# Input projection: splitting the low part of the weight slots on VectorE instead of GpSimd, with `lo_ready` now counted by both engines

A Trainium2 kernel in raw Bass, reviewed for correctness before it was run.

## The reference

~~~python
import jax, jax.numpy as jnp
from jax import lax
import numpy as np
D_MODEL = 1024
BATCH = 1
SEQ = 512
DEPTH = 2
GRID_W = 64
CTX_LEN = 256
HEAD_DIM = 64
N_MIXERS = 4
GROUP_HEADS = D_MODEL // (N_MIXERS * HEAD_DIM)
GROUP_WIDTH = GROUP_HEADS * HEAD_DIM
KV_HEADS = GROUP_HEADS // 2
KV_WIDTH = KV_HEADS * HEAD_DIM
Q_BLOCK = 128
WINDOW = 128
ROPE_THETA = 10000.0
GLA_DK = HEAD_DIM // 2
GLA_KW = GROUP_HEADS * GLA_DK
GLA_GATE_RANK = 16
GLA_GATE_TAU = 16.0
GLA_CHUNK = 64
MLSTM_CHUNK = 64
D_FF = 4 * D_MODEL
N_MOD = 6
EPS = 1e-6
NEG = -1e30
IN_SPLITS = (GROUP_WIDTH, KV_WIDTH, KV_WIDTH,
             GROUP_WIDTH, KV_WIDTH, KV_WIDTH,
             GLA_KW, GLA_KW, GROUP_WIDTH, GROUP_WIDTH, 2 * GLA_GATE_RANK,
             GROUP_WIDTH, GROUP_WIDTH, GROUP_WIDTH, GROUP_WIDTH,
             2 * GROUP_HEADS, 2 * GROUP_HEADS)
IN_WIDTH = sum(IN_SPLITS)
kernel_name = 'hybrid_parallel_heads_dit_block'
def rms_norm(x, g):
    xf = x.astype(jnp.float32)
    y = xf * lax.rsqrt(jnp.mean(xf * xf, axis=-1, keepdims=True) + EPS)
    return (y * g.astype(jnp.float32)).astype(x.dtype)
def heads(a, dim=HEAD_DIM):
    return a.reshape(a.shape[:-1] + (-1, dim))
def _flip(a):
    return jnp.flip(a, axis=1)
def _ident(a):
    return a
def axial_rope(n_tokens):
    rows = n_tokens // GRID_W
    row = jnp.repeat(jnp.arange(rows, dtype=jnp.float32), GRID_W)
    col = jnp.tile(jnp.arange(GRID_W, dtype=jnp.float32), rows)
    n_freq = HEAD_DIM // 4
    inv = ROPE_THETA ** (-jnp.arange(n_freq, dtype=jnp.float32) / n_freq)
    ang = jnp.concatenate([row[:, None] * inv, col[:, None] * inv], axis=-1)
    return jnp.cos(ang), jnp.sin(ang)
def apply_rope(x, cos, sin):
    xf = x.astype(jnp.float32)
    x1, x2 = xf[..., 0::2], xf[..., 1::2]
    c, s = cos[:, None, :], sin[:, None, :]
    y = jnp.stack([x1 * c - x2 * s, x1 * s + x2 * c], axis=-1).reshape(x.shape)
    return y.astype(x.dtype)
def context_attention(q, k, v, sink):
    B_, L, H, d = q.shape
    G = k.shape[2]
    R = H // G
    qg = q.reshape(B_, L, G, R, d)
    s = jnp.einsum('blgrd,bmgd->bgrlm', qg, k, preferred_element_type=jnp.float32) * d ** -0.5
    if sink is not None:
        s_sink = jnp.broadcast_to(sink.astype(jnp.float32).reshape(1, G, R, 1, 1), s.shape[:-1] + (1,))
        s = jnp.concatenate([s, s_sink], axis=-1)
    w = jax.nn.softmax(s, axis=-1)[..., :L]
    o = jnp.einsum('bgrlm,bmgd->blgrd', w.astype(v.dtype), v)
    return o.reshape(B_, L, H * d)
def global_block_attention(q, k, v, k_c, v_c):
    B_, S, H, d = q.shape
    G = k.shape[2]
    R = H // G
    nb = S // Q_BLOCK
    scale = d ** -0.5
    qb = q.reshape(B_, nb, Q_BLOCK, G, R, d).transpose(1, 0, 2, 3, 4, 5)
    def one_block(qi):
        s_lat = jnp.einsum('bqgrd,bkgd->bgrqk', qi, k, preferred_element_type=jnp.float32) * scale
        s_ctx = jnp.einsum('bqgrd,bcgd->bgrqc', qi, k_c, preferred_element_type=jnp.float32) * scale
        w = jax.nn.softmax(jnp.concatenate([s_lat, s_ctx], axis=-1), axis=-1).astype(v.dtype)
        return (jnp.einsum('bgrqk,bkgd->bqgrd', w[..., :S], v)
                + jnp.einsum('bgrqc,bcgd->bqgrd', w[..., S:], v_c))
    o = lax.map(one_block, qb)
    return o.transpose(1, 0, 2, 3, 4, 5).reshape(B_, S, H * d)
def window_block_attention(q, k, v, k_c, v_c, sink):
    B_, S, H, d = q.shape
    G = k.shape[2]
    R = H // G
    L = k_c.shape[1]
    nb = S // Q_BLOCK
    scale = d ** -0.5
    pad = ((0, 0), (Q_BLOCK, Q_BLOCK), (0, 0), (0, 0))
    kp = jnp.pad(k, pad).reshape(B_, nb + 2, Q_BLOCK, G, d)
    vp = jnp.pad(v, pad).reshape(B_, nb + 2, Q_BLOCK, G, d)
    kw = jnp.concatenate([kp[:, :-2], kp[:, 1:-1], kp[:, 2:]], axis=2)
    vw = jnp.concatenate([vp[:, :-2], vp[:, 1:-1], vp[:, 2:]], axis=2)
    qb = q.reshape(B_, nb, Q_BLOCK, G, R, d)
    s_win = jnp.einsum('bnqgrd,bnkgd->bngrqk', qb, kw, preferred_element_type=jnp.float32) * scale
    qpos = jnp.arange(nb)[:, None] * Q_BLOCK + jnp.arange(Q_BLOCK)[None, :]
    kpos = jnp.arange(nb)[:, None] * Q_BLOCK - Q_BLOCK + jnp.arange(3 * Q_BLOCK)[None, :]
    ok = ((jnp.abs(qpos[:, :, None] - kpos[:, None, :]) <= WINDOW)
          & (kpos >= 0)[:, None, :] & (kpos < S)[:, None, :])
    s_win = jnp.where(ok[None, :, None, None], s_win, NEG)
    s_ctx = jnp.einsum('bnqgrd,bcgd->bngrqc', qb, k_c, preferred_element_type=jnp.float32) * scale
    s_sink = jnp.broadcast_to(sink.astype(jnp.float32).reshape(1, 1, G, R, 1, 1), s_ctx.shape[:-1] + (1,))
    w = jax.nn.softmax(jnp.concatenate([s_win, s_ctx, s_sink], axis=-1), axis=-1).astype(v.dtype)
    K3 = 3 * Q_BLOCK
    o = (jnp.einsum('bngrqk,bnkgd->bnqgrd', w[..., :K3], vw)
         + jnp.einsum('bngrqc,bcgd->bnqgrd', w[..., K3:K3 + L], v_c))
    return o.reshape(B_, S, H * d)
def gla_scan(q, k, v, log_a, state):
    B_, T, H, _ = q.shape
    dv = v.shape[-1]
    nc = T // GLA_CHUNK
    tri = jnp.tril(jnp.ones((GLA_CHUNK, GLA_CHUNK), dtype=bool))
    def chunks(a):
        return a.astype(jnp.float32).reshape(B_, nc, GLA_CHUNK, H, a.shape[-1]).transpose(1, 0, 3, 2, 4)
    def step(S, inp):
        qc, kc, vc, la = inp
        b = jnp.cumsum(la, axis=2)
        rel = jnp.where(tri[:, :, None], b[:, :, :, None, :] - b[:, :, None, :, :], -jnp.inf)
        scores = jnp.einsum('bhtd,bhsd,bhtsd->bhts', qc, kc, jnp.exp(rel))
        o = (jnp.einsum('bhts,bhsv->bhtv', scores, vc)
             + jnp.einsum('bhtd,bhdv->bhtv', qc * jnp.exp(b), S))
        b_end = b[:, :, -1:, :]
        S = (jnp.exp(b_end[:, :, 0, :])[..., None] * S
             + jnp.einsum('bhsd,bhsv->bhdv', kc * jnp.exp(b_end - b), vc))
        return S, o
    S, o = lax.scan(step, state, (chunks(q), chunks(k), chunks(v), chunks(log_a)))
    return o.transpose(1, 0, 3, 2, 4).reshape(B_, T, H, dv), S
def mlstm_scan(q, k, v, i_pre, log_f, state):
    B_, T, H, _ = q.shape
    dv = v.shape[-1]
    nc = T // MLSTM_CHUNK
    tri = jnp.tril(jnp.ones((MLSTM_CHUNK, MLSTM_CHUNK), dtype=bool))
    def chunks4(a):
        return a.astype(jnp.float32).reshape(B_, nc, MLSTM_CHUNK, H, a.shape[-1]).transpose(1, 0, 3, 2, 4)
    def chunks3(a):
        return a.astype(jnp.float32).reshape(B_, nc, MLSTM_CHUNK, H).transpose(1, 0, 3, 2)
    def step(carry, inp):
        C, n, m = carry
        qc, kc, vc, ic, fc = inp
        F = jnp.cumsum(fc, axis=-1)
        logw = jnp.where(tri, F[..., :, None] - F[..., None, :] + ic[..., None, :], -jnp.inf)
        log_inter = F + m[..., None]
        m_t = jnp.maximum(log_inter, jnp.max(logw, axis=-1))
        w = jnp.exp(logw - m_t[..., None])
        w_inter = jnp.exp(log_inter - m_t)
        qk = jnp.einsum('bhtd,bhsd->bhts', qc, kc) * w
        num = (jnp.einsum('bhts,bhsv->bhtv', qk, vc)
               + w_inter[..., None] * jnp.einsum('bhtd,bhdv->bhtv', qc, C))
        den = jnp.sum(qk, axis=-1) + w_inter * jnp.einsum('bhtd,bhd->bht', qc, n)
        h = num / jnp.maximum(jnp.abs(den), jnp.exp(-m_t))[..., None]
        F_end = F[..., -1]
        log_end = F_end[..., None] - F + ic
        m_new = jnp.maximum(F_end + m, jnp.max(log_end, axis=-1))
        w_end = jnp.exp(log_end - m_new[..., None])
        decay = jnp.exp(F_end + m - m_new)
        C = decay[..., None, None] * C + jnp.einsum('bhs,bhsd,bhsv->bhdv', w_end, kc, vc)
        n = decay[..., None] * n + jnp.einsum('bhs,bhsd->bhd', w_end, kc)
        return (C, n, m_new), h
    state, h = lax.scan(step, state, (chunks4(q), chunks4(k), chunks4(v), chunks3(i_pre), chunks3(log_f)))
    return h.transpose(1, 0, 3, 2, 4).reshape(B_, T, H, dv), state
def mixer_global_gqa(z, zc, p, cos, sin, ctx_out):
    q = apply_rope(rms_norm(heads(z[0]), p['g_q_a']), cos, sin)
    k = apply_rope(rms_norm(heads(z[1]), p['g_k_a']), cos, sin)
    v = heads(z[2])
    k_c = rms_norm(heads(zc[1]), p['g_k_a'])
    v_c = heads(zc[2])
    o = global_block_attention(q, k, v, k_c, v_c)
    o_c = context_attention(rms_norm(heads(zc[0]), p['g_q_a']), k_c, v_c, None) if ctx_out else None
    return o, o_c
def mixer_window_gqa(z, zc, p, cos, sin, ctx_out):
    q = apply_rope(rms_norm(heads(z[0]), p['g_q_b']), cos, sin)
    k = apply_rope(rms_norm(heads(z[1]), p['g_k_b']), cos, sin)
    v = heads(z[2])
    k_c = rms_norm(heads(zc[1]), p['g_k_b'])
    v_c = heads(zc[2])
    o = window_block_attention(q, k, v, k_c, v_c, p['sink_b'])
    o_c = context_attention(rms_norm(heads(zc[0]), p['g_q_b']), k_c, v_c, p['sink_b']) if ctx_out else None
    return o, o_c
def mixer_gla(z, zc, p):
    def prep(parts):
        q, k, v, r, g = parts
        return (heads(q, GLA_DK) * GLA_DK ** -0.5, heads(k, GLA_DK), heads(v), heads(r), g)
    lat, ctx = prep(z), prep(zc)
    def log_decay(g, d):
        g_d = g[..., d * GLA_GATE_RANK:(d + 1) * GLA_GATE_RANK]
        pre = g_d @ p['w_gla_gate'][d] + p['b_gla_gate'][d]
        return heads(jax.nn.log_sigmoid(pre.astype(jnp.float32)) / GLA_GATE_TAU, GLA_DK)
    B_ = lat[0].shape[0]
    outs, outs_c = [], []
    for d in range(2):
        fl = _flip if d == 1 else _ident
        s0 = jnp.zeros((B_, GROUP_HEADS, GLA_DK, HEAD_DIM), jnp.float32)
        o_c, s_ctx = gla_scan(fl(ctx[0]), fl(ctx[1]), fl(ctx[2]), fl(log_decay(ctx[4], d)), s0)
        o_l, _ = gla_scan(fl(lat[0]), fl(lat[1]), fl(lat[2]), fl(log_decay(lat[4], d)), s_ctx)
        outs.append(fl(o_l))
        outs_c.append(fl(o_c))
    def finish(o, r):
        y = rms_norm(o, p['g_gla_out']) * jax.nn.silu(r.astype(jnp.float32))
        return y.reshape(y.shape[:2] + (GROUP_WIDTH,)).astype(r.dtype)
    return finish(outs[0] + outs[1], lat[3]), finish(outs_c[0] + outs_c[1], ctx[3])
def mixer_mlstm(z, zc, p):
    def prep(parts):
        q, k, v, o, i_pre, f_pre = parts
        return (heads(q), heads(k) * HEAD_DIM ** -0.5, heads(v), heads(o), i_pre, f_pre)
    lat, ctx = prep(z), prep(zc)
    def gates(parts, d):
        sl = slice(d * GROUP_HEADS, (d + 1) * GROUP_HEADS)
        ig = parts[4][..., sl].astype(jnp.float32) + p['b_mlstm_i'][d].astype(jnp.float32)
        lf = jax.nn.log_sigmoid(parts[5][..., sl].astype(jnp.float32) + p['b_mlstm_f'][d].astype(jnp.float32))
        return ig, lf
    B_ = lat[0].shape[0]
    outs, outs_c = [], []
    for d in range(2):
        fl = _flip if d == 1 else _ident
        st0 = (jnp.zeros((B_, GROUP_HEADS, HEAD_DIM, HEAD_DIM), jnp.float32),
               jnp.zeros((B_, GROUP_HEADS, HEAD_DIM), jnp.float32),
               jnp.zeros((B_, GROUP_HEADS), jnp.float32))
        ig_c, lf_c = gates(ctx, d)
        ig_l, lf_l = gates(lat, d)
        h_c, st_ctx = mlstm_scan(fl(ctx[0]), fl(ctx[1]), fl(ctx[2]), fl(ig_c), fl(lf_c), st0)
        h_l, _ = mlstm_scan(fl(lat[0]), fl(lat[1]), fl(lat[2]), fl(ig_l), fl(lf_l), st_ctx)
        outs.append(fl(h_l))
        outs_c.append(fl(h_c))
    def finish(h, o):
        y = jax.nn.sigmoid(o.astype(jnp.float32)) * rms_norm(h, p['g_mlstm_out'])
        return y.reshape(y.shape[:2] + (GROUP_WIDTH,)).astype(o.dtype)
    return finish(outs[0] + outs[1], lat[3]), finish(outs_c[0] + outs_c[1], ctx[3])
def squared_relu_mlp(h, w1, w2):
    return jnp.square(jax.nn.relu(h @ w1)) @ w2
def hybrid_layer(x, xc, mod, mod_c, p, cos, sin, ctx_out):
    sh1, sc1, ga1, sh2, sc2, ga2 = jnp.split(mod[:, None, :], N_MOD, axis=-1)
    sh1c, sc1c, ga1c, sh2c, sc2c, ga2c = jnp.split(mod_c, N_MOD, axis=-1)
    offs = np.cumsum(IN_SPLITS)[:-1].tolist()
    h = rms_norm(x, p['g_norm1']) * (1.0 + sc1) + sh1
    hc = rms_norm(xc, p['g_norm1']) * (1.0 + sc1c) + sh1c
    z = jnp.split(h @ p['w_in'], offs, axis=-1)
    zc = jnp.split(hc @ p['w_in'], offs, axis=-1)
    o_a, oc_a = mixer_global_gqa(z[0:3], zc[0:3], p, cos, sin, ctx_out)
    o_b, oc_b = mixer_window_gqa(z[3:6], zc[3:6], p, cos, sin, ctx_out)
    o_c, oc_c = mixer_gla(z[6:11], zc[6:11], p)
    o_d, oc_d = mixer_mlstm(z[11:17], zc[11:17], p)
    y = jnp.concatenate([o_a, o_b, o_c, o_d], axis=-1) @ p['w_out']
    x = x + ga1 * y
    x = x + ga2 * squared_relu_mlp(rms_norm(x, p['g_norm2']) * (1.0 + sc2) + sh2, p['w_mlp1'], p['w_mlp2'])
    if ctx_out:
        yc = jnp.concatenate([oc_a, oc_b, oc_c, oc_d], axis=-1) @ p['w_out']
        xc = xc + ga1c * yc
        xc = xc + ga2c * squared_relu_mlp(rms_norm(xc, p['g_norm2']) * (1.0 + sc2c) + sh2c, p['w_mlp1'], p['w_mlp2'])
    return x, xc
def setup_inputs(seed: int = 0) -> dict:
    key = jax.random.key(seed)
    ks = jax.random.split(key, 24)
    f32 = jnp.float32
    nrm = lambda k, shape, s: jax.random.normal(k, shape, f32) * s
    D = D_MODEL
    return {
        'x': nrm(ks[0], (BATCH, SEQ, D), 1.0),
        'c': nrm(ks[1], (BATCH, D), 1.0),
        'ctx': nrm(ks[2], (BATCH, CTX_LEN, D), 1.0),
        'c_ctx': nrm(ks[3], (D,), 1.0),
        'w_mod': nrm(ks[4], (DEPTH, D, N_MOD * D), 0.5 * D ** -0.5),
        'b_mod': nrm(ks[5], (DEPTH, N_MOD * D), 0.02),
        'g_norm1': 1.0 + nrm(ks[6], (DEPTH, D), 0.02),
        'g_norm2': 1.0 + nrm(ks[7], (DEPTH, D), 0.02),
        'w_in': nrm(ks[8], (DEPTH, D, IN_WIDTH), D ** -0.5),
        'g_q_a': 1.0 + nrm(ks[9], (DEPTH, HEAD_DIM), 0.02),
        'g_k_a': 1.0 + nrm(ks[10], (DEPTH, HEAD_DIM), 0.02),
        'g_q_b': 1.0 + nrm(ks[11], (DEPTH, HEAD_DIM), 0.02),
        'g_k_b': 1.0 + nrm(ks[12], (DEPTH, HEAD_DIM), 0.02),
        'sink_b': nrm(ks[13], (DEPTH, GROUP_HEADS), 0.5),
        'w_gla_gate': nrm(ks[14], (DEPTH, 2, GLA_GATE_RANK, GLA_KW), GLA_GATE_RANK ** -0.5),
        'b_gla_gate': nrm(ks[15], (DEPTH, 2, GLA_KW), 0.1),
        'g_gla_out': 1.0 + nrm(ks[16], (DEPTH, HEAD_DIM), 0.02),
        'b_mlstm_i': nrm(ks[17], (DEPTH, 2, GROUP_HEADS), 0.1),
        'b_mlstm_f': 3.0 + nrm(ks[18], (DEPTH, 2, GROUP_HEADS), 0.5),
        'g_mlstm_out': 1.0 + nrm(ks[19], (DEPTH, HEAD_DIM), 0.02),
        'w_out': nrm(ks[20], (DEPTH, D, D), D ** -0.5),
        'w_mlp1': nrm(ks[21], (DEPTH, D, D_FF), D ** -0.5),
        'w_mlp2': nrm(ks[22], (DEPTH, D_FF, D), D_FF ** -0.5),
    }
def reference(x, c, ctx, c_ctx, w_mod, b_mod, g_norm1, g_norm2, w_in, g_q_a, g_k_a, g_q_b, g_k_b, sink_b,
              w_gla_gate, b_gla_gate, g_gla_out, b_mlstm_i, b_mlstm_f, g_mlstm_out, w_out, w_mlp1, w_mlp2):
    cos, sin = axial_rope(x.shape[1])
    s_c = jax.nn.silu(c)
    s_cc = jax.nn.silu(c_ctx)
    xc = ctx
    for l in range(DEPTH):
        mod = s_c @ w_mod[l] + b_mod[l]
        mod_c = s_cc @ w_mod[l] + b_mod[l]
        p = {'g_norm1': g_norm1[l], 'g_norm2': g_norm2[l], 'w_in': w_in[l],
             'g_q_a': g_q_a[l], 'g_k_a': g_k_a[l], 'g_q_b': g_q_b[l], 'g_k_b': g_k_b[l], 'sink_b': sink_b[l],
             'w_gla_gate': w_gla_gate[l], 'b_gla_gate': b_gla_gate[l], 'g_gla_out': g_gla_out[l],
             'b_mlstm_i': b_mlstm_i[l], 'b_mlstm_f': b_mlstm_f[l], 'g_mlstm_out': g_mlstm_out[l],
             'w_out': w_out[l], 'w_mlp1': w_mlp1[l], 'w_mlp2': w_mlp2[l]}
        x, xc = hybrid_layer(x, xc, mod, mod_c, p, cos, sin, l < DEPTH - 1)
    return x
_drawn_inputs = setup_inputs
def setup_inputs(seed=0):
    import zlib
    import numpy as np
    out = dict(_drawn_inputs(seed))
    spreads = {}
    factors = {'g_norm1': 6.718,
     'g_norm2': 4.381,
     'g_q_a': 8.0,
     'g_k_a': 8.0,
     'g_q_b': 8.0,
     'g_k_b': 8.0,
     'sink_b': 8.0,
     'b_gla_gate': 8.0,
     'g_gla_out': 8.0,
     'b_mlstm_i': 64.0,
     'g_mlstm_out': 64.0}
    for name, (base, spread) in spreads.items():
        noise = np.random.default_rng([zlib.crc32(name.encode()), seed]).standard_normal(out[name].shape)
        drawn = base * np.exp(spread * noise) if base else spread * noise
        out[name] = __import__('jax').numpy.asarray(drawn.astype(out[name].dtype))
    for name, factor in factors.items():
        out[name] = (out[name] * factor).astype(out[name].dtype)
    return out
~~~

## The kernel before

This version passed the check below.

Parts that the change does not touch are left out, as marked.

~~~python
import numpy as np
import concourse.bass as bass
from concourse import mybir
F32 = mybir.dt.float32
F32R = mybir.dt.float32r
BF16 = mybir.dt.bfloat16
U8 = mybir.dt.uint8
ALU = mybir.AluOpType
ACT = mybir.ActivationFunctionType
AX_X = mybir.AxisListType.X
P = 128
D_MODEL = 1024
SEQ = 512
CTX = 256
T = SEQ + CTX
DEPTH = 2
GRID_W = 64
HD = 64
KD = D_MODEL // P
TILES = T // P
LAT_TILES = SEQ // P
GLA_DK = 32
GATE_RANK = 16
GLA_TAU = 16.0
ROPE_THETA = 10000.0
EPS = 1e-6
BIG = 1e30
N_MOD = 6
WC = 256
MOD_SLOTS = N_MOD * D_MODEL // WC
IN_SLOTS = 12
OUT_SLOTS = D_MODEL // WC
QUARTERS = 4
BLOCKS = 4
PROJ = IN_SLOTS + OUT_SLOTS
LAYER_SLOTS = PROJ + QUARTERS * 2 * BLOCKS
PHASES = 14
FIRST_MODS = 8
FEATS = 13
G_OF = (0, 0, 1, 2, 2, 3)
MOD_AT = ((0, 0), (0, 1), (1, 0), (2, 0), (2, 1), (3, 0), (3, 1), (4, 0))
IN_MODS = len(MOD_AT)
OUT_MODS = (8, 0)
Q_MODS = 2
Q_ROWS = 8
M_ROWS = Q_ROWS * (QUARTERS - 1)
ROW_SLOTS = (0, 2, 4, 5)
ROW_AT = (4, 8, 17, 21, 25, 29, 33, 37)
ROWS = M_ROWS + len(ROW_AT)
A_PHASES = 7
B_SLOTS = 4
Q1_STEPS = 2 * A_PHASES + 2 * B_SLOTS
B_TILES = ("21", "11", "12", "22")
Y_PHASES = (1, 2, 5)
FRESH = (0, 1, 2)
PAST_SUMS = (1, 4, 5)
SCALED = (9, 10, 11, 12)
LAST_OF_X = {8: (0, 0), 11: (1, 1), 12: (0, 1), 13: (1, 0)}
PREP_AT = 41
OUT_PARTS = ((0, 4), (4, 7), (7, 8))
LOW_PARTS = 4
KEEP_PARTS = 3
FEAT_OF = {(0, 0): 6, (0, 1): 7, (1, 0): 12, (3, 0): 10, (3, 1): 11, (4, 0): 8, (4, 1): 9,
           (6, 0): 0, (6, 1): 1, (7, 0): 2, (7, 1): 3, (8, 0): 4, (8, 1): 5}
GROUPS = [(s, m) for s in range(IN_SLOTS) for m in range(2) if (s, m) != (1, 1)]
VC_SLOT, VD_SLOT, VAB_SLOT, R_SLOT = 2, 5, 9, 10
LEVELS_AT = 22
IN_BANK = (4, 5, 6, 7, 6)
GATE_U = 4
RABS = 4
Q_FEATS = (0, 1, 3, 4, 6, 8, 9)
ORDER = ((4, 5, 0, 1, 2, 3), (5, 4, 3, 2, 1, 0))
LEVELS = (64, 32, 16, 8, 4, 2, 1)
C_IDENT, C_BLOCK = 0, P
C_COS = 2 * P
C_SIN = C_COS + SEQ
C_SEL = C_SIN + SEQ
C_HM = C_SEL + 8
C_GROUP = C_HM + 8
C_KEEP = C_GROUP + 2
C_LEVEL = C_KEEP
C_LEFT = C_LEVEL + 8 * P
C_RIGHT = C_LEFT + P
C_ALL = C_RIGHT + P
V_C = 0
V_CC = KD
V_L = 2 * KD
LV_BMOD, LV_G1, LV_G2, LV_GB = 0, 48, 56, 64
LV_GQK = 65
LV_BG = 69
LV_GSW = 71
LV = 75
V_ALL = V_L + LV
# ... lines 94 to 113 left out
def build(nc, x_in, ctx_in, w_big, w_mod, vecs, consts, gla_gate, rows, out):
# ... lines 115 to 123 left out
    RX = cur[0]
    xT = keep("xT", [KD, T])
    raw = [keep(f"raw{r}", [KD, WC]) for r in range(2)]
    w_hi = [keep(f"w_hi{r}", [KD, WC], F32R) for r in range(2)]
    w_lo_at = cur[0]
    w_lo = [keep(f"w_lo{r}", [KD, WC], F32R) for r in range(2)]
    w_sum = [place(f"w_sum{r}", w_lo_at + r * KD * WC * 4, [KD, WC]) for r in range(2)]
    cst = keep("cst", [C_KEEP])
# ... lines 132 to 171 left out
    TB = T * 4
    RH = cur[0]
    RS = RH + KD * TB
    RU = RS + KD * TB
    RV = RU + 16 * TB
    END = RV + 6 * 260 * 4 + 6 * 256 * 4 + 6 * 512 * 4
# ... lines 178 to 182 left out
    SLOT = KD * WC * 4
# ... lines 184 to 200 left out
    SPARE = RU + 15 * TB
# ... lines 202 to 209 left out
    HALF = T // 2
    OPB = 4 * HALF * 4
# ... lines 212 to 280 left out
    ps = nc.alloc_psum_tensor("ps", [P, 4096], F32)
    x_keep = nc.dram_tensor("x_keep", (P, KD * T), F32).ap()
    row_m = raw_m[:].rearrange("p k m -> p (k m)").rearrange("p (x k) -> p x k", x=2)
    cs_row = nc.dram_tensor("cs_row", (1, D_MODEL), F32).ap()
    row_w = raw[1][:].rearrange("p k m -> p (k m)")[:, 0:D_MODEL]
    row_c = raw[1][:].rearrange("p k m -> p (k m)")[:, D_MODEL:2 * D_MODEL]
    op_cache = nc.dram_tensor("op_cache", (7, 2, P, 4 * HALF), F32).ap()
    op_cache1 = nc.dram_tensor("op_cache1", (7, 2, P, 4 * HALF1), F32).ap()
# ... lines 289 to 294 left out
    S = {}
    def sem(name):
        if name not in S:
            S[name] = nc.alloc_semaphore(name)
# ... lines 299 to 309 left out
    MLP_MODS = FIRST_MODS + IN_MODS + OUT_MODS[0]
# ... lines 311 to 325 left out
    IN_BUF = (3, 2, 2)
# ... lines 327 to 366 left out
    END_S = TILES - 1
    TURNS = (5, 4, 6, 7)
# ... lines 369 to 379 left out
    N_W = MLP_1
    def landed(w):
        if w == PROJ + 2:
            return slot_landed(7), 32
        return sem("w_landed"), 16 * (w + 1 if w < PROJ + 2 else w)
    def raw_of(w):
        return raw3 if w == PROJ + 2 else raw[0]
    def slot_done(w):
# ... lines 388 to 435 left out
    PRE_AT = (((0,), (1,)), ((0, 1), ()))
# ... lines 437 to 448 left out
    with blk:
        @blk.sync
        def _(sp):
# ... lines 452 to 464 left out
            def load_w(idx, w):
# ... lines 466 to 469 left out
                elif w == PROJ + 3:
                    sp.wait_ge(sem("lo_ready"), w - 1)
                elif w > 0:
                    sp.wait_ge(sem("lo_ready"), w)
                sp.dma_start(raw_of(w)[:], idx).then_inc(landed(w)[0], 16)
                wts.add()
            def load_row(i):
# ... lines 477 to 506 left out
            for l in range(DEPTH):
                sp.dma_start(rowc[:], rows[l:l + 1, :].to_broadcast([P, rows.shape[1]])).then_inc(sem("lay_landed"), 16)
                sp.dma_start(wg[:], gla_gate[l]).then_inc(sem("lay_landed"), 16)
                w0, d0 = l * PROJ, l * LAYER_SLOTS
                for s in range(IN_SLOTS):
                    for m in range(2):
                        if in_mod(l, s + 1, m) is not None:
# ... lines 514 to 530 left out
                sp.dma_start(xT[:], x_keep.rearrange("p (k t) -> p k t", k=KD)).then_inc(sem("x_back"), 16)
                load_w(wslot(d0 + IN_SLOTS + 2), w0 + IN_SLOTS + 2)
                if l == 0:
                    load_mod(mslot(out_mod(l, 1)))
                load_w(wslot(d0 + IN_SLOTS + 3), w0 + IN_SLOTS + 3)
                if l == DEPTH - 1:
                    def load1(name, n, q):
# ... lines 538 to 551 left out
                    block1("11", 0)
                    sp.wait_ge(sem("big_done"), slot_done(w0 + IN_SLOTS))
                    block1("21", 0)
                    block1("22", 0)
                    sp.wait_ge(sem("lo_ready"), 2 * PROJ)
                    block1("12", 0)
                    for q in range(QUARTERS):
# ... lines 559 to 589 left out
                load_mod(mslot(out_mod(l, 2)))
                sp.wait_ge(sem("big_done"), slot_done(w0 + IN_SLOTS))
                load_block("21", 0, 0)
                load_block("22", 0, 0)
                load_mod(mslot(out_mod(l, 3)))
                sp.wait_ge(sem("lo_ready"), PROJ)
                load_block("11", 0, 0)
                for k in range(4, OUT_MODS[0] - 1):
# ... lines 598 to 657 left out
                    sp.wait_ge(sem("mw_lo"), los.at(12))
                    block("12", 0, 1)
                    if not first:
                        row_pair(3)
                    sp.wait_ge(sem("mw_lo"), los.at(14))
                    block("22", 0, 1)
                    if not first:
                        sp.wait_ge(sem("row_done"), rows_n.at(Q_ROWS))
                        mod(0)
                    mod(1)
                    if not last:
                        sp.wait_ge(sem("mw_lo"), los.at(PHASES + 6))
                        block("21", 1, 0)
                        sp.wait_ge(sem("mw_lo"), los.at(PHASES + 10))
                        block("11", 1, 0)
                        sp.wait_ge(sem("mw_lo"), los.at(PHASES + 12))
                        block("12", 1, 0)
                        op_load(0, 1)
                        sp.wait_ge(sem("mw_lo"), los.at(PHASES + 14))
                        block("22", 1, 0)
                        op_load(1, 1)
                        sp.wait_ge(sem("mod_summed"), mods.at(0))
                        row_pair(0, 1)
                        op_load(2, 1)
                    sums.add(16)
                    los.add(2 * PHASES)
                    bigs.add(2 * PHASES)
                    if not first:
                        rows_n.add(Q_ROWS)
                rows_n = Tally()
                looped = [(sums, 16), (los, 2 * PHASES), (mods, Q_MODS), (bigs, 2 * PHASES), (rows_n, Q_ROWS)]
                mlp_loads(None, 0, True, False)
                with sp.Fori(0, QUARTERS - 2) as i:
                    for t, per in looped:
                        t.enter(i, per)
                    mlp_loads(i, 1, False, False)
                for t, per in looped:
                    t.leave(QUARTERS - 2)
                mlp_loads(None, QUARTERS - 1, False, True)
                load_w(wslot(LAYER_SLOTS), PROJ)
                load_w(wslot(LAYER_SLOTS + 2), PROJ + 2)
                sp.wait_ge(sem("mw_lo"), 2 * PHASES * (QUARTERS - 1) + 26)
                sp.dma_start(row_c, cs_row.to_broadcast([P, D_MODEL])).then_inc(sem("row_landed"), 16)
                load_row(M_ROWS)
                load_w(wslot(LAYER_SLOTS + 1), PROJ + 1)
                sp.wait_ge(sem("x_done"), 8 + 14 * QUARTERS)
            for (done, n), (k0, k1) in zip((("out_ready", 4), ("out_ready", 8), ("out_last", 2)), OUT_PARTS):
                sp.wait_ge(sem(done), n)
                sp.dma_start(out.rearrange("(j p) c -> p j c", p=P)[:, :, k0 * P:k1 * P],
                             xout[:, :, k0 * P:k1 * P]).then_inc(sem("out_stored"), 16)
            sp.wait_ge(sem("out_stored"), 16 * len(OUT_PARTS))
        @blk.gpsimd
        def _(gp):
            def low(n, r, src=raw[0]):
                gp.wait_ge(sem("hi_ready"), n)
                for x in range(LOW_PARTS):
                    ks = slice(x * KD // LOW_PARTS, (x + 1) * KD // LOW_PARTS)
                    ins = nc.gpsimd.tensor_tensor(w_lo[r][:, ks, :], src[:, ks, :],
                                                  w_hi[r][:, ks, :].bitcast(F32), ALU.subtract)
                ins.then_inc(sem("lo_ready"), 1)
            def lows(a, b):
                with gp.Fori(0, (b - a) // 2) as i:
                    low(i * 2 + (a + 1), 0)
                    low(i * 2 + (a + 2), 1)
            c = {}
            def T_(name):
                return c.setdefault(name, Tally())
            def gla_step(l, q):
                n = n_q(l)
                def exponents(li):
                    ek = eqk[li % 2][:, 1, :]
                    tt = nc.gpsimd.tensor_tensor
                    tt(level_half(ek, l, li, 0), level_ref(l, li, 0), level_half(bb[0], l, li, 0), ALU.subtract)
                    tt(level_half(ek, l, li, 1), level_ref(l, li, 1), level_half(bb[1], l, li, 1),
                       ALU.subtract).then_inc(sem("ek_raw"), 1)
                def decayed_k(li):
                    gp.wait_ge(sem("ek_ready"), 7 * l + li)
                    ek = eqk[li % 2][:, 1, 0:n]
                    nc.gpsimd.tensor_tensor(ek, ft[7][:, 0:n], ek, ALU.mult).then_inc(sem("kl_ready"), 1)
                x = q - LEVELS_AT
                if q == 16:
                    gp.wait_ge(sem("decay_sums"), 2 * TILES * (l + 1))
                    exponents(1)
                elif 0 <= x < 14 and x % 2 == 0:
                    decayed_k(x // 2 + 1)
                elif 0 <= x < 12:
                    li = (x - 1) // 2 + 2
                    if li >= 3:
                        gp.wait_ge(sem("lev_done"), 16 * l + 2 * (li - 1))
                    exponents(li)
            def in_proj(l):
                for s in range(IN_SLOTS):
                    w = l * PROJ + s + 2
                    for q in range(4 * s, 4 * s + 3):
                        gla_step(l, q)
                    if 4 * s + 3 == LEVELS_AT + 1:
                        gla_step(l, 4 * s + 3)
                    low(w + 1, w % 2, raw_of(w))
                    if 4 * s + 3 != LEVELS_AT + 1:
                        gla_step(l, 4 * s + 3)
            def finish_c(l):
                nj = n_q(l) // P
                yc = y_c[:, 0:nj, :]
                gp.wait_ge(sem("yc_ready"), TILES * l + nj)
                gp.wait_ge(sem("oc_done"), TILES * l + nj)
                nc.gpsimd.tensor_tensor(sq_c[:, 0:nj, :], yc, yc, ALU.mult).then_inc(sem("sqc_ready"), 1)
                gp.wait_ge(sem("gate_ready"), 2 * l + 1)
                gp.wait_ge(sem("sqc_ready"), 2 * l + 1)
                nc.gpsimd.tensor_tensor(yc, yc, ro[:, 0:nj, 0:256], ALU.mult).then_inc(sem("sqc_ready"), 1)
                gp.wait_ge(sem("sqc_ready"), 2 * (l + 1))
                gp.wait_ge(sem("rstdc_ready"), l + 1)
                yc = yc.rearrange("p j (h c) -> p (j h) c", c=64)
                nc.gpsimd.tensor_tensor(yc, yc, bc(ms_c[:, 0:nj * 4], 64), ALU.mult).then_inc(sem("c_ready"), 1)
            def spread_rows(l):
                gp.wait_ge(sem("rows_split"), l + 1)
                gp.wait_ge(sem("big_done"), slot_done(l * PROJ + IN_SLOTS - 1))
                for j in range(n_q(l) // P):
                    if j == 3:
                        gp.wait_ge(sem("msc_ready"), l + 1)
                    ins = nc.gpsimd.tensor_tensor(spread[j // 3][:, j % 3], row_parts[:, cols(j)].bitcast(F32).unsqueeze(1)
                                                  .to_broadcast([P, 4, P]), bc(row4, P), ALU.mult)
                ins.then_inc(sem("spread_ready"), 1)
            def mlstm(l):
                def weigh_values(s):
                    for d in range(2):
                        j = ORDER[d][s]
                        if s >= 1:
                            gp.wait_ge(sem("ud_done"), step_n(l, s - 1, d))
                        nc.gpsimd.tensor_tensor(vw[:, d], vd1[:, j], bc(col[:, j, 0, 2 + d, :], 65),
                                                ALU.mult).then_inc(sem("vw_ready"), 1)
                def add_outputs(s):
                    for d in range(2):
                        if not joins(l, s):
                            continue
                        gp.wait_ge(sem("hh_ready"), join_n(l, s, d))
                        dst = y_d[:, ORDER[d][s], :].rearrange("p (h c) -> p h c", h=4)
                        nc.gpsimd.tensor_tensor(dst, dst, hh[:, d], ALU.add).then_inc(sem("yd_ready"), 1)
                gp.wait_ge(sem("scb_done"), pairs_to(l))
                gp.wait_ge(sem("vd_ones"), l + 1)
                for s in range(TILES):
                    if s < END_S:
                        weigh_values(s)
                    if s >= 2:
                        add_outputs(s - 2)
                add_outputs(END_S - 1)
            def gate_d(l):
                nj = n_q(l) // P
                gp.wait_ge(sem("gate_ready"), 2 * (l + 1))
                gp.wait_ge(sem("sqd_ready"), l + 1)
                yd = y_d[:, 0:nj, :]
                nc.gpsimd.tensor_tensor(yd, yd, ro[:, 0:nj, 256:512], ALU.mult).then_inc(sem("yd_gated"), 1)
            for l in range(DEPTH):
                if l == 1:
                    low(l * PROJ + 1, 0)
                    gp.wait_ge(sem("h_ready"), KD + 6)
                low(l * PROJ + 2, 1)
                in_proj(l)
                finish_c(l)
                spread_rows(l)
                mlstm(l)
                gate_d(l)
                lows(l * PROJ + IN_SLOTS + 2, (l + 1) * PROJ)
            gp.wait_ge(tile_landed("22"), TILE1 + 16)
            gp.wait_ge(sem("mw_sum"), SUM1 + 2)
            for c_ in range(2):
                at = chunk(raw21, c_)
                nc.gpsimd.tensor_tensor(at, at, chunk(raw22, c_), ALU.add).then_inc(sem("mw_sum"), 1)
        @blk.scalar
        def _(act):
# ... lines 827 to 831 left out
            def split_hi(w, i=None):
# ... lines 833 to 838 left out
                else:
# ... lines 840 to 842 left out
                    elif w >= 2:
                        act.wait_ge(sem("big_done"), slot_done(w - 2))
                nc.scalar.activation(w_hi[w % 2][:], raw_of(w)[:], ACT.Copy).then_inc(sem("hi_ready"), 1)
            own = Tally()
            def step(ins):
# ... lines 848 to 962 left out
            def sigmoid(l, which, e, src):
                step(nc.scalar.activation(e, src, ACT.Exp, scale=-1.0))
                step(nc.scalar.activation(e, e, ACT.Ln, bias=1.0))
                nc.scalar.activation(e, e, ACT.Exp, scale=-1.0).then_inc(sem("sigmoid_ready"), 1)
            def gla_step(l, q):
                n = n_q(l)
                def level_exp(li):
# ... lines 970 to 987 left out
                def widest(hf):
# ... lines 989 to 997 left out
                    ins.then_inc(sem("lev_copied"), 1)
                x = q - LEVELS_AT
                if q == 5:
                    act.wait_ge(sem("absf_ready"), l + 1)
# ... lines 1002 to 1042 left out
                elif x == 12:
                    for d in range(2):
                        nc.scalar.activation(bb[d][:, 0:n], bb[d][:, 0:n], ACT.Exp,
                                             scale=1.0 / GLA_TAU).then_inc(sem("bexp_ready"), 1)
                elif LEVELS_AT + 16 <= q < LEVELS_AT + 16 + n // P // 2:
                    for j in (2 * (q - LEVELS_AT - 16), 2 * (q - LEVELS_AT - 16) + 1):
                        act.wait_ge(sem("oc_done"), TILES * l + j + 1)
                        nc.scalar.activation(y_c[:, j, :], bank(4 + j % 4, 0, 256), ACT.Copy).then_inc(sem("yc_ready"), 1)
# ... lines 1051 to 1103 left out
            def in_proj(l):
                scale = {6: GLA_DK ** -0.5, 10: HD ** -0.5, 11: HD ** -0.5}
                pending = None
                for s in range(IN_SLOTS):
                    for m in range(2):
                        q = 4 * s + 2 * m
# ... lines 1110 to 1112 left out
                        if s > 0 and in_mod(l, s, m) is not None:
                            pending = MOD_AT.index((s, m))
                            mod_copy(pending)
                        gla_step(l, q)
                        if (s, m) in GROUPS:
                            big.add()
# ... lines 1119 to 1132 left out
                        if m == 1:
                            split_hi(l * PROJ + s + 2)
                        gla_step(l, q + 1)
            def attention(l):
                pairs = att_pairs(l)
# ... lines 1138 to 1240 left out
            def high_w1(q, P_, c_):
# ... lines 1242 to 1255 left out
                else:
                    act.wait_ge(sem("big_done"), slot_done(2 * PROJ - 2 + P_))
                nc.scalar.activation(w_part1(w_hi[r], P_, c_), w_part1(raw_of1(P_), P_, c_), ACT.Copy).then_inc(sem("mw_hi"), 1)
            def high_a1(P_):
                if P_ >= 3:
# ... lines 1261 to 1324 left out
            def high_w(P_, c_):
# ... lines 1326 to 1333 left out
                act.wait_ge(sem("big_done"), big.at(2 * (P_ - 2) + c_ + 1))
                nc.scalar.activation(chunk(w_hi[r], c_), src, ACT.Copy).then_inc(sem("mw_hi"), 1)
            def high_a(P_, n_t, first):
                h = n_t // 2
# ... lines 1338 to 1440 left out
            for l in range(DEPTH):
# ... lines 1442 to 1453 left out
                for s in range(OUT_SLOTS):
                    square(2 * s, n_t, x_total)
                    if s < 2:
                        split_hi(w0 + IN_SLOTS + s + 2)
                    elif s == 2 and l == 0:
                        act.wait_ge(sem("big_done"), slot_done(w0 + IN_SLOTS + 2))
                        for c_ in range(2):
                            high_w(0, c_)
# ... lines 1462 to 1502 left out
        def _(dve):
# ... lines 1504 to 1577 left out
            def low_w0():
                dve.wait_ge(sem("hi_ready"), 1)
                v.tensor_tensor(w_lo[0][:], raw[0][:], w_hi[0][:].bitcast(F32), ALU.subtract).then_inc(sem("lo_ready"), 1)
            def add_square(k, n_t):
                if 0 < k < KD - 1:
# ... lines 1583 to 1590 left out
            def norm(l, which, n_t):
# ... lines 1592 to 1619 left out
                dve.wait_ge(sem("rstd_ready"), T_("rstd").add(2 if l == 1 and which == 1 else 1))
                def low(k):
                    dve.wait_ge(sem("h_hi_ready"), T_("hhi").add())
                    if k == 0:
# ... lines 1624 to 1626 left out
                for k in range(KD):
                    ahead = first and k > 0 and k % 2 == 0
                    if ahead:
                        low(k - 1)
                        first_gain(k // 2)
                    if k >= 2:
                        dve.wait_ge(sem("h_full"), T_("hf").n + k - 1)
                    v.tensor_tensor(tmp[k % 2][:, 0:n_t], xT[:, k, 0:n_t], tmp[3][:, 0:n_t],
                                    ALU.mult).then_inc(sem("t_ready"), 1)
                    if first and k == 0:
                        first_rows(1)
                    if k >= 1 and not ahead:
                        low(k - 1)
                    if first and k in (1, 3):
                        first_rows(2 + k // 2)
                low(KD - 1)
                if first:
                    make_masks()
                T_("hf").add(KD)
            def maxima(l, u, hb, sa0, sb0, e0):
                m, j, p = att_pairs(l)[u]
                lo, _, _ = key_span(m, j)
                h = p + 2 * hb
                ready = sem("nbb_ready" if hb else "nba_ready")
                dve.wait_ge(*((sem("sca_done"), sa0 + u + 1), (sem("scb_done"), sb0 + u + 1))[hb])
                if u >= 2:
                    dve.wait_ge(sem("exp_done"), e0 + 2 * u - 2)
                    if att_pairs(l)[u - 2][0] == 1:
                        dve.wait_ge(sem("es_ready"), sinks_to(l, u - 2))
                if m == 0:
                    v.tensor_reduce(nb[:, u % 2, hb:hb + 1], bank(2 * hb, lo, T - lo), AX_X, ALU.max,
                                    negate=True).then_inc(ready, 1)
                else:
                    step(v.tensor_reduce(mx[:, u % 2, hb:hb + 1], bank(2 * hb, lo, T - lo), AX_X, ALU.max,
                                         negate=True))
                    v.tensor_tensor(nb[:, u % 2, hb:hb + 1], mx[:, u % 2, hb:hb + 1], nsink[:, h:h + 1],
                                    ALU.min).then_inc(ready, 1)
            def in_proj(l):
                pending = None
                for s in range(IN_SLOTS):
                    for m in range(2):
                        q = 4 * s + 2 * m
                        if pending is not None and (s, m) in GROUPS:
                            mod_out(pending)
                            pending = None
                        if in_mod(l, s, m) is not None and s == 0:
                            pending = in_mod(l, s, m)
                            mod_copy(bank(7, 256 * (1 - m), WC), 2 - m)
                        elif in_mod(l, s, m) is not None:
                            sum_n.add()
                            mod_n.add()
                        gla_step(l, q)
                        if (s, m) == GROUPS[-1]:
                            maxima(l, 0, 0, T_("sca").n, T_("scb").n, T_("exp").n)
                            maxima(l, 0, 1, T_("sca").n, T_("scb").n, T_("exp").n)
                            normed(l, 5)
                        if (s, m) in GROUPS:
                            big.add()
                            if (s, m) not in FEAT_OF:
                                tokens(l, s, m)
                        row_at(l, q)
                        gla_step(l, q + 1)
                        row_at(l, q + 1)
                v.memset(vd1[:, :, :, 64:65], 1.0).then_inc(sem("vd_ones"), 1)
            def tokens(l, s, m):
                g = group_of(s, m)
                dve.wait_ge(sem("big_done"), big.at(0))
                j0, n = token_tiles(l, s, m)
                src = group_at(g, 0, n * 256).rearrange("p (j c) -> p j c", j=n)
                if s == VAB_SLOT:
                    dve.wait_ge(sem("qe_ready"), 2 * (l + 1))
                    dst = v_ab[:, j0:j0 + n, :]
                elif s == VC_SLOT:
                    dst = vc[:, j0:j0 + n, :]
                elif s == VD_SLOT:
                    dst = vd1[:, j0:j0 + n, :, 0:64]
                    src = pair(g, 0, n * 256).rearrange("p (j h c) -> p j h c", j=n, h=4)
                else:
                    dst = ro[:, j0:j0 + n, (s - R_SLOT) * 256:(s - R_SLOT + 1) * 256]
                v.tensor_copy(dst, src).then_inc(sem("vt_ready"), 1)
            def gla_step(l, q):
                n = n_q(l)
                qc, kc = ft[6], ft[7]
                x = q - LEVELS_AT
                if q == 5:
                    mlstm_gates(l, 0)
                elif l == 1 and q == 8:
                    absolutes(l, 0)
                    absolutes(l, 1)
                    dve.wait_ge(sem("pre_done"), 2 * (l + 1))
                    mlstm_gates(l, 1)
                elif l == 1 and q == 11:
                    softplus(l, 0)
                    softplus(l, 1)
                elif l == 1 and q == 12:
                    to_ends(l)
                elif l == 0 and q in (9, 10):
                    absolutes(l, q - 9)
                elif l == 0 and q in (11, 12):
                    softplus(l, q - 11)
                elif q == 13:
                    if l == 0:
                        to_ends(l)
                    dve.wait_ge(sem("x_kept"), 16 * KEEP_PARTS * (l + 1))
                    v.memset(snap[:, 0, ORDER[0][0], :], 0.0)
                    v.memset(snap[:, 1, ORDER[1][0], :], 0.0)
                    if l == 0:
                        dve.wait_ge(sem("pre_done"), 2 * (l + 1))
                        mlstm_gates(l, 1)
                elif q == 14:
                    dve.wait_ge(sem("ex_ready"), 2 * (l + 1))
                    for d in range(2):
                        v.tensor_tensor(ex[:, d, :], kc[:], ex[:, d, :], ALU.mult).then_inc(sem("kdec_ready"), 1)
                    mlstm_gates(l, 2)
                elif q == 15:
                    mlstm_gates(l, 3)
                elif q == 16:
# ... lines 1744 to 1854 left out
            def mlstm_gates(l, part):
                gates = ft[12]
                R, F = slice(0, 36), slice(64, 100)
# ... lines 1858 to 2071 left out
            def finish(l):
                n = n_q(l)
                nj = n // P
                yd = y_d[:, 0:nj, :]
                def low(i, k):
                    dve.wait_ge(sem("y_hi"), 8 * l + 4 + i + 1)
                    v.tensor_tensor(yT_lo[:, k, 0:n], bank(4 + 2 * (k % 2), 0, n),
# ... lines 2079 to 2082 left out
                for i, k in enumerate(TURNS):
                    if i == 2:
# ... lines 2085 to 2087 left out
                        v.tensor_tensor(yd, yd, bc(ms_d[:, 0:nj * 4], 64), ALU.mult).then_inc(sem("d_ready"), 1)
                    low(i, k)
            def residual(l, n_t, k, ga):
                mt = modt[l][:].rearrange("p (m c) -> p m c", c=2)
# ... lines 2092 to 2137 left out
            def low_w1(q, P_, c_):
# ... lines 2139 to 2143 left out
                dve.wait_ge(sem("mw_hi"), lo1(q, P_, c_))
                v.tensor_tensor(w_part1(w_lo[r], P_, c_), w_part1(raw_of1(P_), P_, c_), w_part1(w_hi[r], P_, c_).bitcast(F32),
                                ALU.subtract).then_inc(sem("mw_lo"), 1)
            def low_a1(P_):
# ... lines 2148 to 2152 left out
            def t_sum1(n, scaled=0):
                to = t2b1[:]
                if n > 2:
                    P_ = {3: 4, 4: 6}[n]
# ... lines 2157 to 2278 left out
            def t_sum(l, n_t, part, n, first):
# ... lines 2280 to 2284 left out
                elif n != 2:
                    P_ = 7 * part + {1: 2, 3: 4, 4: 6}[n]
# ... lines 2287 to 2312 left out
            def low_w(P_, c_):
                p, r = P_ % 7, P_ % 2
                dve.wait_ge(sem("mw_hi"), his.at(2 * P_ + c_ + 1))
                src = chunk(w_sum[r], c_) if p == 3 else chunk(
                    mlp_raw[{0: "11", 1: "12", 2: "21", 4: "11", 5: "12", 6: "22"}[p]], c_)
                v.tensor_tensor(chunk(w_lo[r], c_), src, chunk(w_hi[r], c_).bitcast(F32),
                                ALU.subtract).then_inc(sem("mw_lo"), 1)
            def low_a(l, n_t, P_, first):
# ... lines 2321 to 2571 left out
        def _(pe):
# ... lines 2573 to 2618 left out
            def passes(r):
                return ((w_hi[r], 0), (w_hi[r], 1), (w_lo[r], 0))
            def feature_spans(n_t):
                return [(0, SEQ)] + ([(SEQ, T)] if n_t == T else [])
            def feature_pair(g, r, mov, n_ts, ready, with_mods=False):
                for k in range(KD):
# ... lines 2625 to 2636 left out
                    for m in range(2):
                        for w in (w_hi[r], w_lo[r]):
                            for a, b in feature_spans(n_ts[m]):
                                mm(pair(g + m, a, b - a), w[:, k, m * P:(m + 1) * P], mov[0][:, k, a:b],
                                   start=(k == 0 and w is w_hi[r]), stop=False)
                    pe.wait_ge(ready[0], ready[1] + k + 1)
                    for m in range(2):
                        for a, b in feature_spans(n_ts[m]):
                            ins = mm(pair(g + m, a, b - a), w_hi[r][:, k, m * P:(m + 1) * P], mov[1][:, k, a:b],
                                     start=False, stop=(k == KD - 1))
                        if k == KD - 1:
                            ins.then_inc(sem("big_done"), 1)
            def feature_group(g, r, m, mov, n_t, ready=None, step=None, late=None):
                spans = [(0, SEQ)] + ([(SEQ, T)] if n_t == T else [])
                if late is not None:
                    for x, (w, hl) in enumerate(passes(r)):
                        if x == 2:
                            pe.wait_ge(sem("lo_ready"), late)
                        for k in range(KD):
                            for a, b in spans:
# ... lines 2657 to 2660 left out
                for k in range(KD):
# ... lines 2662 to 2669 left out
                    if step is not None and k == KD // 2 - 1:
                        gla_step(step[0], step[1])
                if step is not None:
                    gla_step(step[0], step[1] + 1)
            def norm_sum(n_t, acc=tmp[2], n=KD - 2, last=None):
                pe.wait_ge(sem("acc_added"), T_("acc").add(n))
# ... lines 2676 to 2684 left out
            def gate_columns(l, q):
# ... lines 2686 to 2700 left out
                ins.then_inc(sem("r_trans"), 1)
            def gla_step(l, q):
                if q in (8, 9):
                    for d in PRE_AT[l][q - 8]:
# ... lines 2705 to 2731 left out
                elif q in (20, 21):
# ... lines 2733 to 2735 left out
                    gate_columns(l, q - 20)
                elif 0 <= q - LEVELS_AT < 16:
                    level(l, q - LEVELS_AT)
                elif 16 <= q - LEVELS_AT < 16 + n_q(l) // P // 2:
                    gla_out(l, 2 * (q - LEVELS_AT - 16))
                    gla_out(l, 2 * (q - LEVELS_AT - 16) + 1)
                elif 0 <= q - PREP_AT < 6:
                    mean_squares(l, q - PREP_AT)
# ... lines 2744 to 2817 left out
            def in_proj(l):
                h0 = T_("h").n
                pending = False
                for s in range(IN_SLOTS):
                    r = wts.n % 2
                    for m in range(2):
# ... lines 2824 to 2832 left out
                        if m == 0:
                            n_w = wts.add()
                            pe.wait_ge(sem("hi_ready" if (s, m) == (1, 0) else "lo_ready"), n_w)
                        if s > 0 and g >= 2:
                            pe.wait_ge(*evacuated(l, g - 2))
# ... lines 2838 to 2845 left out
                        else:
                            j0, n = token_tiles(l, s, m)
                            for j in range(j0, j0 + n):
# ... lines 2849 to 2853 left out
                                if j == j0 + n // 2 - 1:
                                    gla_step(l, 4 * s + 2 * m)
                                    if (s, m) == GROUPS[-1]:
                                        pe.wait_ge(sem("qk_ready"), 6 * l + 3)
                                        pe.wait_ge(*evacuated(l, g - 1))
                                        scores(l, 0, T_("exp").n)
                            ins.then_inc(sem("big_done"), 1)
                            gla_step(l, 4 * s + 2 * m + 1)
                T_("h").add(KD)
            def attention(l):
# ... lines 2864 to 3016 left out
            def out_proj(l, n_t):
# ... lines 3018 to 3022 left out
                for s in range(OUT_SLOTS):
                    r = wts.n % 2
                    pe.wait_ge(sem("lo_ready"), wts.add())
                    if s == 0:
                        for k in range(KD):
# ... lines 3028 to 3067 left out
            def mlp_quarter1(q):
                def product1(P_):
                    r, ra = (q + P_) % 2, P_ % 3
                    base = 4 if P_ in Y_PHASES else 0
                    ops = (op_hi1[ra], op_lo1[ra])
                    w3 = ((w_hi[r], 0), (w_hi[r], 1), (w_lo[r], 0))
                    def term(g, k):
                        for x, (w, hl) in enumerate(w3):
# ... lines 3076 to 3140 left out
            def product(P_, n_t, first):
# ... lines 3142 to 3144 left out
                ops = (op_hi[ra], op_lo[ra])
                w3 = ((w_hi[r], 0), (w_hi[r], 1), (w_lo[r], 0))
                def term(g, k):
                    for q, (w, hl) in enumerate(w3):
# ... lines 3149 to 3317 left out
def kernel(**inputs):
# ... lines 3319 to 3323 left out
    for l in range(DEPTH):
# ... lines 3325 to 3339 left out
        vrows += [np.tile(a[n][l], 2)[None] for n in ("g_q_a", "g_k_a", "g_q_b", "g_k_b")]
        vrows.append(a["b_gla_gate"][l])
        vrows += [np.tile(a[n][l].reshape(-1, 2)[:, ::-1].reshape(-1), 2)[None] for n in ("g_q_a", "g_k_a", "g_q_b", "g_k_b")]
# ... lines 3343 to 3346 left out
        row_list.append(np.concatenate([a["sink_b"][l], np.tile(a["g_gla_out"][l], 4), np.tile(a["g_mlstm_out"][l], 4)]))
# ... lines 3348 to 3352 left out
    args = [nc.dram_tensor(n, v.shape, F32, kind="ExternalInput").ap() for n, v in arrays.items()]
    out = nc.dram_tensor("out", (SEQ, D_MODEL), F32, kind="ExternalOutput").ap()
# ... lines 3355 to 3358 left out
~~~

## The change

Each weight slot is split into a high part on ScalarE and a low remainder `raw - w_hi`. During the input projection most of the remainders move from GpSimd, which needs four slow instructions for each, to one VectorE subtract per slot, issued in the first half of each projection step. GpSimd keeps slot 1 of each layer, slot 16, the last slot handled at the end of the input projection, and the two slots in `lows`. A wait on `lo_ready` inside GpSimd's `low` keeps the shared counter in slot order.

~~~diff
--- before.py
+++ after.py
@@ -709,8 +709,10 @@
         @blk.gpsimd
         def _(gp):
             def low(n, r, src=raw[0]):
                 gp.wait_ge(sem("hi_ready"), n)
+                if n > 3:
+                    gp.wait_ge(sem("lo_ready"), n - 1)
                 for x in range(LOW_PARTS):
                     ks = slice(x * KD // LOW_PARTS, (x + 1) * KD // LOW_PARTS)
                     ins = nc.gpsimd.tensor_tensor(w_lo[r][:, ks, :], src[:, ks, :],
                                                   w_hi[r][:, ks, :].bitcast(F32), ALU.subtract)
@@ -749,13 +751,11 @@
                 for s in range(IN_SLOTS):
                     w = l * PROJ + s + 2
                     for q in range(4 * s, 4 * s + 3):
                         gla_step(l, q)
-                    if 4 * s + 3 == LEVELS_AT + 1:
-                        gla_step(l, 4 * s + 3)
-                    low(w + 1, w % 2, raw_of(w))
-                    if 4 * s + 3 != LEVELS_AT + 1:
-                        gla_step(l, 4 * s + 3)
+                    if s == IN_SLOTS - 1:
+                        low(w + 1, w % 2, raw_of(w))
+                    gla_step(l, 4 * s + 3)
             def finish_c(l):
                 nj = n_q(l) // P
                 yc = y_c[:, 0:nj, :]
                 gp.wait_ge(sem("yc_ready"), TILES * l + nj)
@@ -1684,8 +1684,13 @@
                             big.add()
                             if (s, m) not in FEAT_OF:
                                 tokens(l, s, m)
                         row_at(l, q)
+                        if m == 0 and s > 0:
+                            w = l * PROJ + s + 1
+                            dve.wait_ge(sem("hi_ready"), w + 1)
+                            v.tensor_tensor(w_lo[w % 2][:], raw_of(w)[:], w_hi[w % 2][:].bitcast(F32),
+                                            ALU.subtract).then_inc(sem("lo_ready"), 1)
                         gla_step(l, q + 1)
                         row_at(l, q + 1)
                 v.memset(vd1[:, :, :, 64:65], 1.0).then_inc(sem("vd_ones"), 1)
             def tokens(l, s, m):
~~~

## The check

The check is the build for the chip, then a run in the instruction-level simulator with its race detector on. The run must end, and the outputs must be finite and agree with the reference within bounds. The ways it can end:

A. it passes
B. a data race: two accesses to the same memory (SBUF, PSUM or DRAM) that nothing orders, a PSUM bank conflict among them
C. a semaphore race: a wait that different increments can meet, or an increment or clear that is not ordered with a wait and can change what the wait sees
D. deadlock or hang: instructions wait on each other for ever, whether the build finds the cycle, the simulator stops, or the run times out
E. NaN or inf turns up in an output or on the way
F. wrong values: finite, but they differ from the reference by more than the check allows
G. a read of memory that was never written or still holds another tile's data, or an access out of bounds
H. the build refuses the kernel: no space, an operand or instruction that the hardware rules do not allow, or a check of the builder such as low-precision accumulation
I. the chip stops the program with an error

## The review, before the run

**Coverage.** GpSimd keeps w = l·16+1 and w = l·16+13, the two slots in `lows`, and w = 16. VectorE takes `w = l * PROJ + s + 1` for s = 1..11, which is l·16+2 to l·16+12, and w = 0 through `low_w0`. Every slot is split once, so the totals PROJ and 2·PROJ still come out.

**Operands.** The subtract has the same operands, dtypes and shapes as `low_w0`. Values do not change.

**`w_lo` and `w_hi` reuse.** VectorE waits for `hi_ready >= w + 1`. ScalarE's `split_hi(w)` first waits for `slot_done(w - 2)`, so TensorE has finished with `w_lo[w % 2]`. The next write of `w_hi[w % 2]` waits for `slot_done(w)`, which needs the new low part. Safe.

**Deadlock.**
- VectorE's split at step s needs the high part from ScalarE's step s-1, m = 1. From s = 2 on in layer 0, and from s = 3 on in layer 1, that needs a load waiting for VectorE's split at step s-1.
- TensorE needs the result at step s+1.
- A cycle would need ScalarE at q ≤ 4s-2 to wait for VectorE at q ≥ 4s+1, and none of the visible waits do. For example, `absf_ready` at q = 5 follows the split at s = 1, whose high part ScalarE made at s = 0.
- The row loads and `x_kept` stores on the sync queue are partly hidden, so some doubt remains.

**`if n > 3` in `low`.** In `lows`, `n` is `i * 2 + (a + 1)` with the loop variable `i`. If the comparison gives a condition object that counts as true, the wait is emitted as wanted. If it refuses conversion to bool, the build stops.

**Order of increments on `lo_ready`.** Two engines now increment one counter, so neighbouring increments must be ordered where a wait relies on the count in between.
- VectorE to GpSimd, n = 14 and 30: covered by the new `gp.wait_ge(sem("lo_ready"), n - 1)`.
- GpSimd to VectorE, layer 0, w = 2: VectorE does not wait on `lo_ready`. Slot 2 uses `raw[0]`, and its load waits for `lo_ready >= 2`, so `hi_ready >= 3` implies that GpSimd's increment for w = 1 has happened. Safe.
- GpSimd to VectorE, layer 1, w = 18: this chain is missing. `raw_of(PROJ + 2)` is `raw3`, and slot 18 is loaded before slot 17: `load_w(wslot(LAYER_SLOTS + 2), PROJ + 2)` precedes `load_w(wslot(LAYER_SLOTS + 1), PROJ + 1)`. The load therefore cannot depend on slot 17's split.
- ScalarE's split of 18 waits for its landing and for slot 16's matmuls. Those matmuls need only `lo_ready >= 17`.
- VectorE at s = 1 then waits for `hi_ready >= 19` and increments. No shown line orders this after GpSimd's `low(18, 1)`, which itself is held back by `gp.wait_ge(sem("h_ready"), KD + 6)`.

From 17, the step to 18 can thus come from GpSimd (slot 17) or VectorE (slot 18). Two waits depend on which it was:
- TensorE's `late` wait for `lo_ready >= 18` before reading `w_lo[1]`.
- The load of slot 19, `sp.wait_ge(sem("lo_ready"), w - 1)`, which overwrites the `raw[0]` that GpSimd is still reading.

In the old code both increments came from GpSimd in program order, so the early load into `raw3` was harmless.

In simulated time GpSimd probably finishes first, since slot 16 and a ScalarE copy still lie ahead of VectorE. Values would then be right, but a detector that goes by ordering should object. The existing code separates unordered counts: slot 18's landing uses `slot_landed(7)` instead of `w_landed`.

**Least trust:** the VectorE split at l = 1, s = 1, which has no `lo_ready >= 18` wait.

A 0.26, B 0.06, C 0.48, D 0.07, E 0.01, F 0.02, G 0.01, H 0.08, I 0.01

Forecast: C

## The result

The version failed with a semaphore race.

~~~text
SemaphoreRace: DVE (I-5968) increments semaphore 117:lo_ready from 18 to 19 and is not ordered after SP (I-623)'s wait for it >= 18, which can be met by Pool (I-949) (incremented it to 18) and also by this update: on hardware the wait may pass after either.
~~~

## The repair

A later version passed the same check. Against the failing version:

~~~diff
--- before.py
+++ after.py
@@ -704,20 +704,18 @@
             for (done, n), (k0, k1) in zip((("out_ready", 4), ("out_ready", 8), ("out_last", 2)), OUT_PARTS):
                 sp.wait_ge(sem(done), n)
                 sp.dma_start(out.rearrange("(j p) c -> p j c", p=P)[:, :, k0 * P:k1 * P],
                              xout[:, :, k0 * P:k1 * P]).then_inc(sem("out_stored"), 16)
             sp.wait_ge(sem("out_stored"), 16 * len(OUT_PARTS))
         @blk.gpsimd
         def _(gp):
             def low(n, r, src=raw[0]):
                 gp.wait_ge(sem("hi_ready"), n)
-                if n > 3:
-                    gp.wait_ge(sem("lo_ready"), n - 1)
                 for x in range(LOW_PARTS):
                     ks = slice(x * KD // LOW_PARTS, (x + 1) * KD // LOW_PARTS)
                     ins = nc.gpsimd.tensor_tensor(w_lo[r][:, ks, :], src[:, ks, :],
                                                   w_hi[r][:, ks, :].bitcast(F32), ALU.subtract)
                 ins.then_inc(sem("lo_ready"), 1)
             def lows(a, b):
                 with gp.Fori(0, (b - a) // 2) as i:
                     low(i * 2 + (a + 1), 0)
                     low(i * 2 + (a + 2), 1)
@@ -747,18 +745,19 @@
                     if li >= 3:
                         gp.wait_ge(sem("lev_done"), 16 * l + 2 * (li - 1))
                     exponents(li)
             def in_proj(l):
                 for s in range(IN_SLOTS):
                     w = l * PROJ + s + 2
                     for q in range(4 * s, 4 * s + 3):
                         gla_step(l, q)
                     if s == IN_SLOTS - 1:
+                        gp.wait_ge(sem("lo_ready"), w)
                         low(w + 1, w % 2, raw_of(w))
                     gla_step(l, 4 * s + 3)
             def finish_c(l):
                 nj = n_q(l) // P
                 yc = y_c[:, 0:nj, :]
                 gp.wait_ge(sem("yc_ready"), TILES * l + nj)
                 gp.wait_ge(sem("oc_done"), TILES * l + nj)
                 nc.gpsimd.tensor_tensor(sq_c[:, 0:nj, :], yc, yc, ALU.mult).then_inc(sem("sqc_ready"), 1)
                 gp.wait_ge(sem("gate_ready"), 2 * l + 1)
@@ -1682,18 +1681,19 @@
                             normed(l, 5)
                         if (s, m) in GROUPS:
                             big.add()
                             if (s, m) not in FEAT_OF:
                                 tokens(l, s, m)
                         row_at(l, q)
                         if m == 0 and s > 0:
                             w = l * PROJ + s + 1
                             dve.wait_ge(sem("hi_ready"), w + 1)
+                            dve.wait_ge(sem("lo_ready"), w)
                             v.tensor_tensor(w_lo[w % 2][:], raw_of(w)[:], w_hi[w % 2][:].bitcast(F32),
                                             ALU.subtract).then_inc(sem("lo_ready"), 1)
                         gla_step(l, q + 1)
                         row_at(l, q + 1)
                 v.memset(vd1[:, :, :, 64:65], 1.0).then_inc(sem("vd_ones"), 1)
             def tokens(l, s, m):
                 g = group_of(s, m)
                 dve.wait_ge(sem("big_done"), big.at(0))
                 j0, n = token_tiles(l, s, m)
~~~

## Which parts matter

Each of these was run through the same check:

- only the part of the repair at lines 713 to 714 (from `if n > 3:`) of the failing version: failed with a semaphore race, as before
- only the part of the repair at lines 756 to 756 (from `low(w + 1, w % 2, raw_of(w))`) of the failing version: failed with a semaphore race, as before
- only the part of the repair at lines 1691 to 1691 (from `v.tensor_tensor(w_lo[w % 2][:], raw_of(w)[:], w_hi[w % 2][:].bitcast(F`) of the failing version: passed the check

## Why

**The count.** Slot w's split lifts `lo_ready` from w to w + 1. Before the change GpSimd made every increment after slot 0, in program order. A wait for `lo_ready >= w + 1` therefore meant that slot w, and all slots before it, had been split.

**The change of hands.** After the change, layer 1 (l = 1, PROJ = 16) has two incrementers next to each other:

- GpSimd runs `low(l * PROJ + 2, 1)`, which is slot 17, and raises the count from 17 to 18. This comes after `gp.wait_ge(sem("h_ready"), KD + 6)`.
- VectorE at s = 1 has `w = l * PROJ + s + 1` = 18 and raises the count from 18 to 19. Its one new wait is `dve.wait_ge(sem("hi_ready"), w + 1)`, that is `hi_ready >= 19`.

**Why `hi_ready >= 19` does not imply slot 17's split.** `raw_of` places slot 18 in `raw3`. The sync queue issues `load_w(wslot(LAYER_SLOTS + 2), PROJ + 2)` before `load_w(wslot(LAYER_SLOTS + 1), PROJ + 1)`. Slot 18's load thus does not need slot 17's remainder. By the printed part of `split_hi`, ScalarE's copy of slot 18 waits for `slot_done(w - 2)`, slot 16, whose matmuls need only `lo_ready >= 17`. No printed line leads from GpSimd's increment to VectorE's.

**The message.** In the simulated run GpSimd came first: Pool "incremented it to 18", then DVE went "from 18 to 19". Because the two increments are unordered, VectorE's could also have been the one that reached 18. SP's wait for `>= 18` could then pass with slot 17 unsplit. The printed SP wait that fits that value is the branch `elif w == PROJ + 3:`, which waits for `w - 1` = 18 before loading slot 19 into `raw[0]`. A wait for 18 in front of slot 18's load would be stuck, since slot 17 is loaded after it. So the message almost certainly names slot 19's load, though the dump does not tie I-623 to a line.

**Layer 0 is different.** By the printed branches, slot 2's load waits for `lo_ready >= 2`, so `hi_ready >= 3` already implies GpSimd's increment for slot 1. The report agrees, naming the count 18 and not 2.

**The repair.** `dve.wait_ge(sem("lo_ready"), w)` removes the fault. At w = 18 VectorE waits until GpSimd has raised the count to 18. Only GpSimd's increment can then meet SP's wait, and 18 again means that slot 17 is split. Run alone, this part passed. It is a cure: it restores what the count states. For s = 2 to 11 the slot before is VectorE's own, so there the wait adds no order between engines.

The other two parts do not touch this fault; each alone failed as before. Together they move GpSimd's guard out of `low` to the one place where VectorE hands over to GpSimd inside `in_proj`. The value is the same: n - 1 with n = w + 1 is w.

**Not settled.** With the guard in `low` deleted and nothing in its place, the check failed with the same kind of race. No run shows whether the VectorE-to-GpSimd hand-over at 13 and 29 would then be reported in its turn. The cost in time of the new wait is not shown.

## On a chip

It could do harm if VectorE finished slot 18 before GpSimd finished slot 17: SP could pass its wait at 18 and load slot 19 over the `raw[0]` that GpSimd is still reading, spoiling `w_lo[1]` with no error. This rests on the code, on the tool's remark that on hardware the wait may pass after either, and on the Trainium skill's "Trainium Architecture — The Big Picture", which says that engines run in parallel and synchronize only through semaphores. Nothing shown says how often that order would occur; in the simulated run GpSimd came first.

## The review in hindsight

The review was right. The deciding step was to take the neighbouring pairs of increments on `lo_ready` that the change gave to different engines and ask for a chain between them, separately in each layer. That found layer 0 closed by the load's own wait. It found layer 1 open, because slot 18 goes to `raw3` and is loaded before slot 17.

It named the semaphore, the counts 17 to 19, the missing `lo_ready >= 18` wait on VectorE and SP's wait for slot 19's load. The tool then reported the same semaphore, engines and values, and the missing wait is the part of the repair that passes alone.

One statement went further than the print: "TensorE's `late` wait for `lo_ready >= 18`". The value passed as `late` stands in lines left out, and the report concerns SP only. The doubt whether `if n > 3` would build in `lows` was settled by the run, which got past the build.

## What to carry to other kernels

When part of a counted job moves to a second engine, list the increments of the shared semaphore in order and mark every place where the incrementing engine changes. Where a wait relies on the count in between, such a place needs a chain from the earlier increment to the later one; here a wait by the second engine for the count before its own was enough to pass the check. Check every layer or trip by itself, since a prefetch into a separate buffer can remove a chain that holds elsewhere. A run in which the increments happen to come in the right order does not make the wait sound.
